# A change to a kernel

A Trainium2 kernel in raw Bass. Each change is traced through the code before it is run; then its result is given, and at the end why.

## The inputs

From the reference program:

~~~python
D_MODEL = 1024
BATCH = 1
SEQ = 256
DEPTH = 2
DEC_BATCH = 1
DEC_SEQ = 256
PAST_LEN = 128
N_EVEN = (DEPTH + 1) // 2
N_ODD = DEPTH // 2
ALPHA = (2.0 * DEPTH) ** 0.25
BETA = (8.0 * DEPTH) ** -0.25
LN_EPS = 1e-5
D_FF = 2816
CONV_W = 4
CONV_PAD_LEFT = 2
ML_WIDTH = D_MODEL
ML_HEADS = 4
ML_DH = ML_WIDTH // ML_HEADS
ML_QKV_BLOCK = 4
ML_NBLK = ML_WIDTH // ML_QKV_BLOCK
ML_CHUNK = 128
LRU_WIDTH = D_MODEL
LRU_BLOCKS = 16
LRU_BDIM = LRU_WIDTH // LRU_BLOCKS
LRU_C = 8.0
HG_HEADS = 8
HG_DH = 128
HG_WIDTH = HG_HEADS * HG_DH
HG_CHUNK = 16
RET_HEADS = 4
RET_DK = 256
RET_DV = 256
RET_QK_WIDTH = RET_HEADS * RET_DK
RET_WIDTH = RET_HEADS * RET_DV
RET_CHUNK = 128
ROPE_BASE = 10000.0
EVEN_SIZES = [ML_WIDTH, ML_WIDTH, LRU_WIDTH, LRU_WIDTH]
ODD_SIZES = [HG_WIDTH] * 5 + [RET_QK_WIDTH, RET_QK_WIDTH, RET_WIDTH, RET_WIDTH]
EVEN_IN = sum(EVEN_SIZES)
ODD_IN = sum(ODD_SIZES)
kernel_name = 'hybrid_bidir_mlstm_rglru_hgrn2_retnet_encoder'
~~~

The reference program's inputs, by name, type and shape:

~~~text
x_prompt: float32 [1, 256, 1024]
x_sample: float32 [1, 256, 1024]
ffn_a_w_in: float32 [2, 1024, 5632]
ffn_a_w_out: float32 [2, 2816, 1024]
ffn_b_w_in: float32 [2, 1024, 5632]
ffn_b_w_out: float32 [2, 2816, 1024]
ln_g: float32 [2, 3, 1024]
ln_b: float32 [2, 3, 1024]
ev_w_in: float32 [1, 1024, 4096]
ev_w_out: float32 [1, 2048, 1024]
ml_conv_w: float32 [1, 4, 1024]
ml_conv_b: float32 [1, 1024]
ml_wq: float32 [1, 256, 4, 4]
ml_wk: float32 [1, 256, 4, 4]
ml_wv: float32 [1, 256, 4, 4]
ml_w_ig: float32 [1, 2, 3072, 4]
ml_b_ig: float32 [1, 2, 4]
ml_w_fg: float32 [1, 2, 3072, 4]
ml_b_fg: float32 [1, 2, 4]
ml_norm_g: float32 [1, 1024]
lru_conv_w: float32 [1, 4, 1024]
lru_conv_b: float32 [1, 1024]
lru_w_a: float32 [1, 2, 16, 64, 64]
lru_b_a: float32 [1, 2, 1024]
lru_w_x: float32 [1, 2, 16, 64, 64]
lru_b_x: float32 [1, 2, 1024]
lru_lambda: float32 [1, 2, 1024]
od_w_in: float32 [1, 1024, 9216]
od_w_out: float32 [1, 2048, 1024]
hg_lb_logits: float32 [2, 1024]
hg_norm_g: float32 [1, 1024]
ret_norm_g: float32 [1, 1024]
~~~

## The kernel

This version passes the check below. Parts that the changes do not touch are left out, as marked.

~~~python
from contextlib import ExitStack
import concourse.bass as bass
import numpy as np
from concourse import mybir
F32 = mybir.dt.float32
F32R = mybir.dt.float32r
U8 = mybir.dt.uint8
ALU = mybir.AluOpType
ACT = mybir.ActivationFunctionType
P = 128
SEQS, L = 2, 256
T = SEQS * L
# ... lines 13 to 15 left out
KD = D // P
FF = 2816
FT = FF // P
# ... lines 19 to 24 left out
NH = 4
# ... lines 26 to 31 left out
SUB_POOL = (4, 5, 6, 7)
LOW_DVE = (4, 7)
LOW_POOL = tuple(k for k in range(KD) if k not in LOW_DVE)
YN = KD + 1
# ... lines 36 to 49 left out
def build(nc, a):
# ... lines 51 to 97 left out
    lt = at("sb_lt", [P, 4, T], F32, fa[0] - 4 * T * 4)
# ... lines 99 to 153 left out
    late = ha[0]
# ... lines 155 to 166 left out
    assert ra[0] <= late
    ra = [late]
# ... lines 169 to 175 left out
    def vc(name, i, n=1):
        return vec[:, bass.ds(VEC[name][0] + i, n)]
# ... lines 178 to 188 left out
    with ExitStack() as ctx:
        ps = ctx.enter_context(nc.psum_tensor("ps", [P, 8, T], F32))
        def sem(name):
            return ctx.enter_context(nc.semaphore("s_" + name))
        const_in, odd_in, out_done = sem("const_in"), sem("odd_in"), sem("out_done")
        x_in = [[sem(f"x_in{q}_{k}") for k in range(0, KD, 2)] for q in range(SEQS)]
        raw_in, bd_in = [sem("raw_in0"), sem("raw_in1")], sem("bd_in")
        hi_done, lo_done, w_used = sem("hi_done"), sem("lo_done"), sem("w_used")
        prep_d, prep_a = sem("prep_d"), sem("prep_a")
        step_done = sem("step_done")
        y_done, mean_mm, sum_done, sq_done = sem("y_done"), sem("mean_mm"), sem("sum_done"), sem("sq_done")
# ... lines 200 to 205 stand in the diff
        silu_done, glu_done, h_done = sem("silu_done"), sem("glu_done"), sem("h_done")
        um_zero, u_ev, c_lin, c_done, bd_done = sem("um_zero"), sem("u_ev"), sem("c_lin"), sem("c_done"), sem("bd_done")
        q_mm, q_ev = sem("q_mm"), sem("q_ev")
        rows_mm, grow_ev, f_mm, i_mm, neg_done, marg_mm = (
            sem(n) for n in ("rows_mm", "grow_ev", "f_mm", "i_mm", "neg_done", "marg_mm"))
        vt_mm, vt_ev = sem("vt_mm"), sem("vt_ev")
        rows_a, g_done, marg_done, thr_done, gT_mm, gT_ev = (
            sem(n) for n in ("rows_a", "g_done", "marg_done", "thr_done", "gT_mm", "gT_ev"))
        mb_mm, part_in, qk_mm, t_done, e_done, s_done = (
            sem(n) for n in ("mb_mm", "part_in", "qk_mm", "t_done", "e_done", "s_done"))
        scan_done, sum_out = sem("scan_done"), sem("sum_out")
        den_mm, abs_done, dmax_done, att_done, z_done = (
            sem(n) for n in ("den_mm", "abs_done", "dmax_done", "att_done", "z_done"))
        pv_mm, hv_done, hsq_done = (sem(n) for n in ("pv_mm", "hv_done", "hsq_done"))
        hvar_mm, hvar_in, hrstd_done = sem("hvar_mm"), sem("hvar_in"), sem("hrstd_done")
        mix_done = sem("mix_done")
        lzero, lu_ev, lx_done, lg_mm, gelu_done, lt_done = (
            sem(n) for n in ("lzero", "lu_ev", "lx_done", "lg_mm", "gelu_done", "lt_done"))
        la_done, lw_done, lsq_done, lix_done = (
            sem(n) for n in ("la_done", "lw_done", "lsq_done", "lix_done"))
        a_sig, a_i, a_q, a_kq, a_g, a_vt_mm, a_vt = (
            sem(n) for n in ("a_sig", "a_i", "a_q", "a_kq", "a_g", "a_vt_mm", "a_vt"))
        a_diag_mm, a_diag, a_cp, a_lv_mm, a_up, a_pred = (
            sem(n) for n in ("a_diag_mm", "a_diag", "a_cp", "a_lv_mm", "a_up", "a_pred"))
        a_off_mm, a_off, a_pv, a_sq, a_var, a_vin, a_rstd = (
            sem(n) for n in ("a_off_mm", "a_off", "a_pv", "a_sq", "a_var", "a_vin", "a_rstd"))
        r_q, r_k, rv_ev, rg_ev, rvt_mm, rvt_ev, rqk_mm, ratt_done, rz_ev, rz_done = (
            sem(n) for n in ("r_q", "r_k", "rv_ev", "rg_ev", "rvt_mm", "rvt_ev", "rqk_mm", "ratt_done", "rz_ev",
                             "rz_done"))
        rsq_done = sem("rsq_done")
        kinds = ["ffn", "even", "ffn", "ffn", "odd", "ffn"]
        own = {"ffn": IN_SLOTS, "even": EV_SLOTS, "odd": OD_SLOTS}
        outs = {"ffn": OUT_SLOTS, "even": KD, "odd": KD}
        stages = []
        for kind in kinds:
            n0 = sum(own[k] + outs[k] for k, _, _ in stages)
            stages.append((kind, n0, sum(k == "ffn" for k, _, _ in stages)))
# ... lines 243 to 255 left out
        def ev_before(n):
            seq = EV_SEQ[:n - 1 - 3 * KD]
            return seq[-1][0], sum(v[0] == seq[-1][0] for v in seq)
# ... lines 259 to 272 left out
        class Slot:
            def __init__(self, n0, i, per, j):
                self.half, self.par = n0 // 2 + (per // 2) * i + j // 2, j % 2
                self.n = 2 * self.half + self.par
        def part(q):
            return slice(q * L, (q + 1) * L)
        def upto(tiles, k):
            return sum(m <= k for m in tiles)
        MEAN_BANK, VAR_BANK = (6, 2), (7, 3)
        block = ctx.enter_context(nc.Block())
        @block.sync
        def _(sync):
            def load(src, kt, sl):
                sync.wait_ge(hi_done, sl.n + 1)
                sync.wait_ge(lo_done, sl.n + 1)
                sync.dma_start(raw[:, sl.par, 0:kt * P], src).then_inc(raw_in[sl.par], 16)
            def stream(w, first, n, kt, n0, begun=False):
                with sync.Fori(int(begun), n // 2) as i:
                    for j in range(2):
                        load(slot_of(w, first + 2 * i + j), kt, Slot(n0, i, 2, j))
            def slot_of(w, n):
                return w[bass.ds(n, 1), :, :].rearrange("a p c -> (a p) c")
            for q in range(SEQS):
                load(slot_of(a["w_in"], q), KD, Slot(0, 0, 2, q))
                for k in range(0, KD, 2):
                    sync.dma_start(x[:, k:k + 2, part(q)], a["x_in"][k:k + 2, :, part(q)].rearrange(
                        "k p t -> p k t")).then_inc(x_in[q][k // 2], 16)
            for kind, n0, fi in stages:
                if kind == "ffn":
                    stream(a["w_in"], fi * IN_SLOTS, IN_SLOTS, KD, n0, begun=n0 == 0)
                    stream(a["w_out"], fi * OUT_SLOTS, OUT_SLOTS, KH, n0 + IN_SLOTS)
                elif kind == "even":
# ... lines 305 to 331 left out
            for q in range(SEQS):
                m = SEQS * (len(stages) - 1) + q
                for k in range(KD):
                    if q == 1:
                        sync.wait_ge(x_act, len(BY_ACT) * m + k + 1)
                    elif k in BY_ACT:
# ... lines 338 to 340 left out
                    sync.dma_start(a["out"][k, :, part(q)], x[:, k, part(q)]).then_inc(out_done, 16)
            sync.wait_ge(out_done, 16 * KD * SEQS)
        @block.gpsimd
        def _(pool):
            pool.sem_inc(lo_done, 2)
            def lo(kt, sl):
                pool.wait_ge(hi_done, sl.n + 3)
                n = kt * P
                pool.tensor_tensor(wl[:, sl.par, 0:n], raw[:, sl.par, 0:n], wh[:, sl.par, 0:n].bitcast(F32),
                                   ALU.subtract).then_inc(lo_done, 1)
            def los(n, kt, n0, last, begun=False, ln=None):
                if begun:
                    lo(kt, Slot(n0, 0, 2, 2))
                with pool.Fori(int(begun), n // 2 - 1) as i:
                    for j in range(1, 3):
                        lo(kt, Slot(n0, i, 2, j))
                lo(kt, Slot(n0, n // 2 - 1, 2, 1))
                if last:
                    if ln is not None:
                        pool.wait_ge(sq_done, KD * ln + KD - 2)
                    lo(last, Slot(n0, n // 2 - 1, 2, 2))
            def low_of_x(n, q, tiles):
                g = SEQS * n + q
                for k in tiles:
                    pool.wait_ge(xh_done, KD * g + k + 1)
                    if n and k in BY_ACT:
                        pool.wait_ge(x_act, len(BY_ACT) * (g - SEQS) + upto(BY_ACT, k))
                    pool.tensor_tensor(xl[:, k, part(q)], x[:, k, part(q)], xh[:, k, part(q)].bitcast(F32),
                                       ALU.subtract).then_inc(xl_pool, 1)
# ... lines 370 to 377 stand in the diff
                low_of_x(0, q, LOW_POOL)
            pool.dma_start(con[:], a["con"][:, 0:NC - P]).then_inc(const_in, 16)
            pool.dma_start(mean_f[:], a["con"][:, NC - P:NC]).then_inc(const_in, 16)
            for t, name in ((vec, "vec"), (mask_f, "pmask"), (w4, "w4"), (wgs, "wgs"), (gb, "gb"), (sel, "sel"),
                            (wkr, "wkr"), (gsel, "gsel")):
                pool.dma_start(t[:], a[name]).then_inc(const_in, 16)
            for st, (kind, n0, fi) in enumerate(stages):
                more = st < len(stages) - 1
                if kind == "ffn":
                    los(IN_SLOTS, KD, n0, KH, begun=True)
                    los(OUT_SLOTS, KH, n0 + IN_SLOTS, 0)
                elif kind == "even":
# ... lines 390 to 402 left out
                    with pool.Fori(3 * KD // 2, EV_SLOTS // 2 - 1) as i:
# ... lines 404 to 407 left out
                    los(KD, KD, n0 + EV_SLOTS, KD if more else 0, ln=st)
                else:
                    los(OD_SLOTS, KD, n0, KD, begun=True)
                    los(KD, KD, n0 + OD_SLOTS, KD if more else 0, ln=st)
                centre(st)
                if more:
                    if kind == "ffn":
# ... lines 415 to 419 left out
                    low_of_x(st + 1, 0, LOW_POOL[3:] if kind == "ffn" else LOW_POOL[1:])
# ... lines 421 to 424 left out
        def _(pe):
            pe.sem_inc(w_used, 2)
            def proj_late(bank, kt, sl, rh, rl, between=()):
                pe.wait_ge(hi_done, sl.n + 3)
                out = ps[:, bank, :]
                for k in range(kt):
# ... lines 431 to 436 left out
                for k in range(kt):
                    mm = pe.matmul(out, wl[:, sl.par, k * P:k * P + P], rh(k), start=False, stop=k == kt - 1)
                mm.then_inc(w_used, 1)
            def proj(bank, kt, sl, rh, rl, start=True, stop=True, ks=None):
                first, end = ks or (0, kt)
# ... lines 442 to 445 left out
                for k in range(first, end):
# ... lines 447 to 449 left out
                    mm = pe.matmul(out, w_h, rl(k), start=False, stop=stop and k == kt - 1)
                if end == kt:
# ... lines 452 to 460 left out
            def pair(banks, sls, n, rest=None, after_ffn=True):
# ... lines 462 to 468 left out
                def mul(z, q, w, x_, k, start=False, stop=False):
                    return pe.matmul(out[z][:, part(q)], w[:, sls[z].par, k * P:(k + 1) * P], x_[:, k, part(q)],
# ... lines 471 to 475 left out
                    for z in range(2):
                        mm = mul(z, q, wh, xl, k)
                    return mm
                def first_high(q, k):
                    high_in(q, k)
                    high(0, q, k)
# ... lines 482 to 488 stand in the diff
                    for k in range(4):
                        first_high(0, k)
                    low_in(0, 0)
                    mul(0, 0, wh, xl, 0)
                    pe.wait_ge(hi_done, second.n + 3)
                    for k in range(4):
# ... lines 495 to 498 left out
                    for k in range(4, late):
                        first_high(0, k)
                        high(1, 0, k)
                else:
                    pe.wait_ge(hi_done, second.n + 3)
                    for k in range(late):
# ... lines 505 to 508 left out
                for k in range(late):
                    mul(1, 0, wl, xh, k)
                for k in range(late, KD):
# ... lines 512 to 514 left out
                for k in (3, 5, 6) if after_ffn else (1, 2, 3, 5, 6):
# ... lines 516 to 536 left out
            def ffn_in(fi, n0, st, rest, after_ffn):
                pe.wait_ge(glu_done, FT * fi + 1)
                pair((0, 1), (Slot(n0, 0, 4, 0), Slot(n0, 0, 4, 1)), st, rest, after_ffn)
# ... lines 540 to 542 left out
                with pe.Fori(1, FT // 2) as i:
# ... lines 544 to 547 left out
            def out_phase(ln, n0, kt, parts, second_half=None):
                per = len(parts)
                def tiles(i, first=False):
                    for b in range(2):
                        pe.wait_ge(y_done, YN * ln + (2 if first else 2 * i + b + 1))
                        for kh, (rh, rl) in enumerate(parts):
                            if first and b == 0 and kh == 1:
                                pe.wait_ge(*second_half)
                            if first and per == 1:
                                proj(4 + b, kt, Slot(n0, i, 2, b), rh(b == 0), rl, ks=(0, KD - HT))
                            else:
                                proj(4 + b, kt, Slot(n0, i, 2 * per, per * b + kh), rh(False), rl,
                                     start=kh == 0, stop=kh == per - 1)
                    if first and per == 1:
                        rh, rl = parts[0]
                        for b in range(2):
                            proj(4 + b, kt, Slot(n0, i, 2, b), rh(b == 0), rl, ks=(KD - HT, KD))
                def centre():
                    pe.wait_ge(centre_in, ln + 1)
                    pe.matmul(ps[:, 6, :], mean_r[:], xh[:, 0, :], start=True, stop=True).then_inc(mean_mm, 1)
                tiles(0, first=True)
                if per == 2:
                    centre()
                else:
                    rh, rl = parts[0]
                    for b in range(2):
                        pe.wait_ge(y_done, YN * ln + b + 3)
                        proj_late(4 + b, kt, Slot(n0, 1, 2, b), rh(False), rl, {2: centre} if b == 0 else {})
                last = KD // 2 - 1
                with pe.Fori(3 - per, last) as i:
                    tiles(i)
                pe.wait_ge(y_done, YN * ln + KD - 1)
                for kh, (rh, rl) in enumerate(parts):
                    proj(4, kt, Slot(n0, last, 2 * per, kh), rh(False), rl, start=kh == 0, stop=kh == per - 1)
                def late_half(kh, between):
                    sl, (rh, rl) = Slot(n0, last, 2 * per, per + kh), parts[kh]
                    out = ps[:, 5, part(0)]
                    pe.wait_ge(hi_done, sl.n + 3)
                    for k in range(kt):
                        w_h = wh[:, sl.par, k * P:k * P + P]
                        pe.matmul(out, w_h, rh(False)(k)[:, part(0)], start=False, stop=False)
                        pe.matmul(out, w_h, rl(k)[:, part(0)], start=False, stop=False)
                    pe.wait_ge(lo_done, sl.n + 3)
                    for k in range(kt):
                        if k == kt - 4:
                            between()
                        mm = pe.matmul(out, wl[:, sl.par, k * P:k * P + P], rh(False)(k)[:, part(0)], start=False,
# ... lines 595 to 608 left out
                S, Q, sq, x7 = lt[:, 0, :], lt[:, 1, :], lt[:, 2, :], x[:, KD - 1, :]
                def mean(q):
                    pe.wait_ge(y_done, YN * ln + KD + 2 + q)
                    sums(q, MEAN_BANK, x7, False).then_inc(mean_mm, 1)
                def variance(q):
                    pe.wait_ge(sq_done, KD * ln + KD - 1 + q)
                    sums(q, VAR_BANK, sq, False).then_inc(var_mm, 1)
                def both_sums():
                    pe.wait_ge(sum_done, (KD - 2) * (ln + 1))
                    pe.wait_ge(sq_done, KD * ln + KD - 2)
# ... lines 619 to 621 left out
                pe.wait_ge(y_done, YN * ln + KD)
# ... lines 623 to 629 left out
                pe.wait_ge(y_done, YN * ln + KD + 1)
# ... lines 631 to 636 left out
                if per == 1:
                    pe.wait_ge(sq_done, KD * ln + KD - 2)
                    sums(0, VAR_BANK, Q, True)
                variance(0)
                half(1, 0, 4, kt).then_inc(w_used, 1)
                if per == 2:
                    half(1, 1, 0, kt).then_inc(w_used, 1)
# ... lines 644 to 648 left out
            def head_var(c, bank, src):
                pe.wait_ge(rsq_done, c + 1)
                pe.wait_ge(hv_done, c + 1)
                pe.matmul(ps[:, bank, :], cn("mean_256"), src, start=True, stop=True).then_inc(hvar_mm, 1)
# ... lines 653 to 822 left out
            def odd(n0, st, rest):
# ... lines 824 to 834 left out
                def variance(h):
                    pe.wait_ge(a_sq, h + 1)
                    pe.matmul(ps[:, 3 if h < HG - 1 else 6, :], mean_r[:].bitcast(F32), hsq[:], start=True,
                              stop=True).then_inc(a_var, 1)
# ... lines 839 to 953 left out
                def squares(r):
                    pe.wait_ge(rsq_done, NH + r + 1)
                    pe.wait_ge(hv_done, NH + r + 1)
                    pe.matmul(ps[:, 7, :], cn("mean_256"), rq[:, r % 2, 0, :], start=True, stop=True).then_inc(hvar_mm, 1)
# ... lines 958 to 967 left out
                squares(0)
# ... lines 969 to 972 left out
                for r in range(1, NH):
                    c, more = NH + r, r < NH - 1
# ... lines 975 to 978 left out
                    if more:
# ... lines 980 to 984 left out
                    if more:
# ... lines 986 to 990 left out
                    squares(r)
                    if more:
# ... lines 993 to 998 left out
            for st, (kind, n0, fi) in enumerate(stages):
                if kind == "ffn":
                    ffn_in(fi, n0, st, rest, st == 0 or stages[st - 1][0] == "ffn")
# ... lines 1002 to 1027 left out
        def _(act):
            def split(kt, sl):
                act.wait_ge(raw_in[sl.par], 16 * (sl.half + 1))
                act.wait_ge(w_used, sl.n + 1)
                act.activation(wh[:, sl.par, 0:kt * P], raw[:, sl.par, 0:kt * P], ACT.Copy).then_inc(hi_done, 1)
# ... lines 1033 to 1036 left out
            def constants():
                act.wait_ge(const_in, 16 * 10)
                act.activation(mean_r[:], mean_f[:], ACT.Copy).then_inc(mean_r_in, 1)
# ... lines 1040 to 1048 left out
            def ffn(fi, n0, nxt, ln):
                def tile(i, b, after, begun=False):
                    if not begun:
                        split(KD, Slot(n0, i, 4, 2 * b + 1))
                    split(after, Slot(n0, i, 4, 2 * b + 2))
# ... lines 1054 to 1057 left out
                tile(0, 1, KD)
                with act.Fori(1, FT // 2 - 1) as i:
                    tile(i, 0, KD)
                    tile(i, 1, KD)
                tile(FT // 2 - 1, 0, KD)
                tile(FT // 2 - 1, 1, KH)
                if ln == 0:
# ... lines 1065 to 1081 stand in the diff
                    act.wait_ge(mean_mm, 3 * ln + 2 + q)
                    act.activation(lt[:, 0, part(q)], ps[:, MEAN_BANK[q], part(q)], ACT.Square).then_inc(msq_done, 1)
                def last(q):
                    act.wait_ge(y_done, YN * ln + KD + 2 + q)
                    act.activation(lt[:, 2, part(q)], x[:, KD - 1, part(q)], ACT.Square).then_inc(sq_done, 1)
                def log(q):
                    act.wait_ge(var_in, SEQS * ln + q + 1)
                    act.activation(lt[:, 3, part(q)], lt[:, 3, part(q)], ACT.Ln).then_inc(rstd_done, 1)
                def rstd(q):
                    m = SEQS * ln + q
                    act.wait_ge(rstd_done, 2 * m + 1)
                    act.activation(ps[:, VAR_BANK[q], part(q)], lt[:, 3, part(q)], ACT.Exp, scale=-0.5).then_inc(rstd_done, 1)
                def tile(q, k):
                    m = SEQS * ln + q
                    x_k, h_k, b = x[:, k, part(q)], xh[:, k, part(q)], vc("ln_b", ln * KD + k)
                    if k in BY_ACT or not more and q == 1:
                        act.wait_ge(scaled, KD * m + k + 1)
                        if more:
                            act.activation(h_k, x_k, ACT.Identity, bias=b).then_inc(xh_done, 1)
                            act.wait_ge(xh_done, KD * (m + SEQS) + k + 1)
                        act.activation(x_k, x_k, ACT.Identity, bias=b).then_inc(x_act, 1)
# ... lines 1103 to 1113 stand in the diff
                    split(KD, Slot(stages[ln + 1][1], 0, 2, 0 if ffn_ else 1))
                for k in range(KD):
                    tile(0, k)
                    if k == 3 and ffn_ and more:
                        split(KD, Slot(stages[ln + 1][1], 0, 2, 1))
# ... lines 1119 to 1132 stand in the diff
                ln_and_exp()
                act.wait_ge(hvar_in, c + 1)
                act.activation(r, r, ACT.Ln).then_inc(hrstd_done, 1)
                act.wait_ge(hrstd_done, 2 * c + 1)
                act.activation(r, r, ACT.Exp, scale=-0.5).then_inc(hrstd_done, 1)
            def even(n0):
                def sl(j):
                    return Slot(n0, 0, 2, j)
                def query_out(t):
                    act.wait_ge(q_mm, t + 1)
                    act.activation(q_all[:, t, :], ps[:, Q_BANK, :], ACT.Copy, scale=1.0 / 16.0).then_inc(q_ev, 1)
                def value_out(t):
                    act.wait_ge(vt_mm, t + 1)
                    v = vT[:, :, t * P:(t + 1) * P]
                    if t >= KD - 2:
                        act.activation(v, blocks(ps[:, v_bank(t), :]), ACT.Copy).then_inc(vt_ev, 1)
                        return
                    act.activation(v.rearrange("p b (i c) -> p i b c", i=2),
                                   ps[:, 2:0:-1, 0:NB * 64].rearrange("p i (b c) -> p i b c", b=NB),
                                   ACT.Copy).then_inc(vt_ev, 1)
# ... lines 1153 to 1173 left out
                def lru_in(t):
# ... lines 1175 to 1179 left out
                    act.activation(lum[:, :, 2:2 + L], seqs(ps[:, 1, :]), ACT.Copy).then_inc(lu_ev, 1)
# ... lines 1181 to 1191 left out
                def inner_in(t):
# ... lines 1193 to 1195 left out
                    elif t >= 2:
                        act.wait_ge(vt_mm, t - 1)
                        act.wait_ge(c_lin, t - 1)
                    act.activation(um[:, t % 2, :, 2:2 + L], seqs(ps[:, 0, :]), ACT.Copy).then_inc(u_ev, 1)
                split(KD, sl(2))
                lru_in(0)
                split(KD, sl(3))
                inner_in(0)
                split(KD, sl(4))
                lru_in(1)
                silu(0)
                split(KD, sl(5))
# ... lines 1208 to 1213 left out
                def row_copies():
                    act.wait_ge(rows_mm, 1)
                    act.activation(grow[:], ps[:, 6, 0:L], ACT.Copy).then_inc(grow_ev, 1)
                    query_out(KD - 1)
                for t in range(1, KD):
# ... lines 1219 to 1221 left out
                    split(KD, sl(ev_m(t) + 2))
                    if last:
                        split(KD, sl(ev_g(t) + 2))
                        gelu(t)
                    else:
                        lru_in(t + 1)
                        split(KD, sl(ev_u(t + 1) + 2))
# ... lines 1229 to 1265 left out
                act.activation(gT[:], ps[:, 5, 0:SB * P].rearrange("p (b r) -> p b r", b=SB)[:, :, 0:ROWS],
                               ACT.Copy).then_inc(gT_ev, 1)
# ... lines 1268 to 1270 left out
                for h in range(NH):
# ... lines 1272 to 1291 left out
                    act.activation(q_all[:, HT * h:HT * h + HT, :], ps[:, 4:6, :], ACT.Square).then_inc(hsq_done, 1)
                    act.activation(k_all[:, HT * h:HT * h + HT, :], ps[:, 4:6, :], ACT.Copy).then_inc(hv_done, 1)
                head_rstd(NH - 1, rs[:])
            def odd(n0):
# ... lines 1296 to 1299 left out
                def value(h):
# ... lines 1301 to 1303 left out
                    act.activation(hi_[:], ps[:, 3, :], ACT.Copy).then_inc(a_i, 1)
# ... lines 1305 to 1329 left out
                def mix(h):
# ... lines 1331 to 1333 left out
                    act.activation(hvt[:], blocks(ps[:, 3, :]), ACT.Copy).then_inc(a_vt, 1)
                    for l in range(LEVELS):
# ... lines 1336 to 1343 left out
                        act.activation(halves(KQ_l, 1 << l)[1], halves(Up[:], 1 << l)[1], ACT.Copy).then_inc(a_cp, 1)
                        if l == 0:
                            ahead(od_slot(h, 0))
                        elif l == 2:
                            ahead(od_slot(h, 1))
                            act.activation(rv[:], ps[:, 4, :], ACT.Copy).then_inc(rv_ev, 1)
# ... lines 1350 to 1353 left out
                        elif l == 4:
                            ahead(od_slot(h, 3))
                            act.activation(gst[:, h, :], ps[:, 3, :], ACT.Copy).then_inc(rg_ev, 1)
                            act.wait_ge(rvt_mm, h + 1)
                            act.activation(vst[:, h, :, :], blocks(ps[:, 4, :]), ACT.Copy).then_inc(rvt_ev, 1)
# ... lines 1359 to 1370 left out
                    act.activation(hat[:, 1, :, :], blocks(ps[:, 5, :]), ACT.Copy).then_inc(a_off, 1)
# ... lines 1372 to 1378 left out
                    act.activation(hsq[:], ps[:, 7, :], ACT.Square).then_inc(a_sq, 1)
# ... lines 1380 to 1383 left out
                def ret(r):
                    c, more = NH + r, r < NH - 1
# ... lines 1386 to 1392 left out
                    act.activation(rq[:, r % 2, :, :], o, ACT.Square).then_inc(hsq_done, 1)
                    act.activation(rhv[:], o, ACT.Copy).then_inc(hv_done, 1)
# ... lines 1395 to 1402 left out
            split(KD, Slot(0, 0, 2, 0))
            for q in range(SEQS):
                for k in range(KD):
                    act.wait_ge(x_in[q][k // 2], 16)
                    act.activation(xh[:, k, part(q)], x[:, k, part(q)], ACT.Copy).then_inc(xh_done, 1)
                if q == 0:
                    split(KD, Slot(0, 0, 2, 1))
            for st, (kind, n0, fi) in enumerate(stages):
                more = st < len(stages) - 1
                if kind == "ffn":
                    ffn(fi, n0, more, st)
                elif kind == "even":
                    even(n0)
                    out_splits(n0 + EV_SLOTS, KD, more, st, KD)
                else:
                    odd(n0)
                    out_splits(n0 + OD_SLOTS, KD, more, st, KD, 2)
                layer_norm(st, kind)
        @block.vector
        def _(dve):
            steps = [0]
            def step(ins, n=None):
                steps[0] += 1
                ins.then_inc(step_done, 1)
                dve.wait_ge(step_done, steps[0] + loop[0])
            loop = [0]
            class passes:
                def __init__(self, var, n, per):
                    self.var, self.n, self.per = var, n, per
                def __enter__(self):
                    loop[0], self.at = self.per * self.var, steps[0]
                def __exit__(self, *_):
                    assert steps[0] - self.at == self.per, (steps[0] - self.at, self.per)
                    steps[0] += self.per * (self.n - 1)
                    loop[0] = 0
            def constants():
# ... lines 1439 to 1444 left out
                dve.tensor_scalar(hbias[:], vec[:, bass.ds(VEC["b_a"][0], 4 * KD)], 0.5, None, ALU.mult)
# ... lines 1446 to 1464 left out
            def ffn(fi, n0):
                n_ = FT // 2
                with dve.Fori(0, n_) as i, passes(i, n_, 2):
                    for b in range(2):
# ... lines 1469 to 1474 left out
                        hh_j = hh[:, bass.ds(j, 1), :].rearrange("p a t -> p (a t)")
                        step(dve.tensor_copy(hh_j, hf[:, b, :]))
                        dve.tensor_tensor(hl[:, bass.ds(j, 1), :].rearrange("p a t -> p (a t)"), hf[:, b, :],
                                          hh_j.bitcast(F32), ALU.subtract).then_inc(h_done, 1)
            def residual(ln, n0, per):
                S, Q, sq = (lt[:, k, :] for k in range(3))
                c = ps[:, 6, :]
                def done(i, k):
                    return Slot(n0, i, 2 * per, per * (k + 1) - 1).n + 3
                for k in range(2):
                    dve.wait_ge(w_used, done(0, k))
                    if per == 2:
# ... lines 1487 to 1489 left out
                    ins.then_inc(y_done, 1)
                dve.wait_ge(mean_mm, 3 * ln + 1)
                dve.wait_ge(y_done, YN * ln + 4)
# ... lines 1493 to 1495 left out
                dve.tensor_tensor(sq, x[:, 0, :], x[:, 0, :], ALU.mult)
                step(dve.tensor_tensor(Q, x[:, 1, :], x[:, 1, :], ALU.mult))
                dve.tensor_tensor(Q, Q, sq, ALU.add).then_inc(sq_done, 1)
                def from_c(x_k):
                    if per == 2:
                        return dve.scalar_tensor_tensor(x_k, x_k, ALPHA, c, ALU.mult, ALU.subtract)
                    return dve.tensor_tensor(x_k, x_k, c, ALU.subtract)
                def add(x_k, b, used):
                    dve.wait_ge(w_used, used)
                    dve.tensor_tensor(x_k, x_k, ps[:, 4 + b, :], ALU.add).then_inc(y_done, 1)
                def sums(x_k, k):
# ... lines 1507 to 1517 stand in the diff
                        step(from_c(x_k))
# ... lines 1519 to 1525 stand in the diff
                sums(x[:, last - 1, :], last - 1)
            def layer_norm(ln, kind, slots):
                ffn_, more = kind == "ffn", ln < len(stages) - 1
                own_, zero = KD - len(SUB_POOL), ps[:, VAR_BANK[0], part(1)]
                def last(q):
                    x7 = x[:, KD - 1, part(q)]
                    if q == 0:
                        dve.wait_ge(half_mm, ln + 1)
                    else:
                        dve.wait_ge(w_used, slots + 2)
                    dve.tensor_tensor(x7, x7, ps[:, 5 - q, part(q)], ALU.add).then_inc(y_done, 1)
                def variance(q):
# ... lines 1538 to 1547 stand in the diff
                    if k in SUB_POOL and (q == 0 or not more):
                        dve.wait_ge(sub_pool, len(SUB_POOL) * (ln + q) + k + 1 - own_)
                    else:
                        dve.wait_ge(sub_done, (own_ + KD) * ln + own_ * q + k + 1)
                    dve.scalar_tensor_tensor(x_k, x_k, vc("ln_g", ln * KD + k), ps[:, VAR_BANK[q], part(q)],
                                             ALU.mult, ALU.mult).then_inc(scaled, 1)
                    if k in BY_DVE and (more or q == 0):
                        dve.wait_ge(scaled, KD * m + k + 1)
                        dve.scalar_tensor_tensor(x_k, x_k, vc("ln_b", ln * KD + k), zero, ALU.add,
                                                 ALU.add).then_inc(x_dve, 1)
                def low(q, k):
# ... lines 1559 to 1568 stand in the diff
                    if k == (6 if ffn_ else 0):
# ... lines 1570 to 1581 stand in the diff
                for k in range(KD):
                    tile(1, k)
                    if k == LOW_DVE[0] + 2:
                        low(1, LOW_DVE[0])
                low(1, LOW_DVE[1])
                dve.wait_ge(scaled, KD * (SEQS * ln + 2))
            def low_of_x(n, q, k):
# ... lines 1589 to 1592 left out
                dve.tensor_tensor(xl[:, k, part(q)], x[:, k, part(q)], xh[:, k, part(q)].bitcast(F32),
# ... lines 1594 to 1597 left out
            def head_norm(c, v, r, g, tile, z_, yh, yl):
# ... lines 1599 to 1604 left out
                y_h = yh[:, bass.ds(tile, HT), :]
                step(dve.tensor_copy(y_h, v))
                dve.tensor_tensor(yl[:, bass.ds(tile, HT), :], v, y_h.bitcast(F32),
                                  ALU.subtract).then_inc(mix_done, 1)
            def square_sum(c, sq):
                dve.wait_ge(hsq_done, c + 1)
                dve.tensor_tensor(sq[:, 0, :], sq[:, 0, :], sq[:, 1, :], ALU.add).then_inc(rsq_done, 1)
            def conv(src, dst, w, b, t):
                for j in range(4):
                    wj = vc(w, KD * j + t)
                    if j:
                        ins = dve.scalar_tensor_tensor(dst[:], src[:, :, j:j + L], wj, dst[:], ALU.mult, ALU.add)
                    elif b:
                        ins = dve.tensor_scalar(dst[:], src[:, :, 0:L], wj, vc(b, t), ALU.mult, ALU.add)
                    else:
                        ins = dve.tensor_scalar(dst[:], src[:, :, 0:L], wj, None, ALU.mult)
# ... lines 1621 to 1623 left out
            def even(n0):
# ... lines 1625 to 1733 left out
                for h in range(NH):
                    for d, E in enumerate((Ef, Eb)):
                        dve.wait_ge(mb_mm, 4 * h + 3 + d)
                        for q in range(SEQS):
                            own_, other = (0, 1) if d == 0 else (1, 0)
                            row = CW * (2 * d + q) + h
                            full, part = gT[:, own_, row:row + 1], gT[:, other, row:row + 1]
# ... lines 1741 to 1787 left out
            def odd(n0):
# ... lines 1789 to 1805 left out
                def variance(h):
                    dve.wait_ge(a_var, h + 1)
                    dve.tensor_scalar(hrs[:], ps[:, 3 if h < HG - 1 else 6, :], EPS, None, ALU.add).then_inc(a_vin, 1)
# ... lines 1809 to 1886 left out
                def ret(r):
                    c, more = NH + r, r < NH - 1
# ... lines 1889 to 1919 left out
            dve.sem_inc(y_done, 2)
# ... lines 1921 to 1971 left out
def _layout(v):
# ... lines 1973 to 1980 left out
    ffn = [(v["ffn_a_w_in"][0], v["ffn_a_w_out"][0]), (v["ffn_b_w_in"][0], v["ffn_b_w_out"][0]),
# ... lines 1982 to 2042 left out
~~~

## The check

Each version is built for the chip and then run in the instruction-level simulator with its race detector on. The run must end, and the outputs must be finite and agree with the reference within bounds. A version can fail by a data race, a semaphore race, a deadlock, NaN or inf, wrong values, a read of memory that it has not written, or a refusal by the build. The simulator fills memory that was never written with NaN and refuses most reads of bytes that still belong to an earlier tile.

## Change 1, to the kernel above

~~~diff
--- before.py
+++ after.py
@@ -200,6 +200,7 @@
         centre_in, mean_r_in = sem("centre_in"), sem("mean_r_in")
         var_mm, var_in, rstd_done = sem("var_mm"), sem("var_in"), sem("rstd_done")
         half_mm = sem("half_mm")
+        mix_sq = sem("mix_sq")
         msq_done, mean_ev, sub_done, sub_pool = sem("msq_done"), sem("mean_ev"), sem("sub_done"), sem("sub_pool")
         x_dve, x_act, xh_done, xl_pool, xl_dve = (sem(n) for n in ("x_dve", "x_act", "xh_done", "xl_pool", "xl_dve"))
         scaled = sem("scaled")
@@ -370,8 +371,9 @@
             def centre(ln, q=0):
                 pool.wait_ge(mean_ev, ln + q + 1)
                 pool.wait_ge(sq_done, KD * ln + KD - 1 + q)
+                mean = lt[:, 3 - q, part(1 - q)]
                 for k in SUB_POOL:
-                    pool.tensor_tensor(x[:, k, part(q)], x[:, k, part(q)], lt[:, 1, part(q)],
+                    pool.tensor_tensor(x[:, k, part(q)], x[:, k, part(q)], mean,
                                        ALU.subtract).then_inc(sub_pool, 1)
             for q in range(SEQS):
                 lo(KD, Slot(0, 0, 2, q))
@@ -482,7 +484,7 @@
                     mul(0, q, wl, xh, k)
                     if q == 0 and rest and k in rest:
                         rest[k]()
-                late = KD - 1 if after_ffn else 3
+                late = KD - 1
                 pe.wait_ge(hi_done, first.n + 3)
                 pe.wait_ge(lo_done, first.n + 3)
                 if after_ffn:
@@ -1065,17 +1067,31 @@
                     constants()
                 out_splits(n0 + IN_SLOTS, KH, False, ln)
             def out_splits(n0, kt, nxt, ln, n=OUT_SLOTS, begun=1):
+                def squares(k):
+                    act.wait_ge(y_done, YN * ln + k + 3)
+                    act.wait_ge(sq_done, KD * ln + k - 1)
+                    act.activation(lt[:, 2, :], x[:, bass.ds(k, 1), :].rearrange("p a t -> p (a t)"), ACT.Square).then_inc(
+                        mix_sq, 1)
+                mixer = n == KD
                 for j in range(begun, 5):
                     split(kt, Slot(n0, 0, 2, j))
                     if j == n // KD + 1:
                         act.wait_ge(y_done, YN * ln + 3)
                         act.activation(xh[:, 0, :], x[:, 0, :], ACT.Copy).then_inc(centre_in, 1)
+                if mixer:
+                    squares(2)
                 with act.Fori(2, n // 2 - 1) as i:
-                    split(kt, Slot(n0, i, 2, 1))
-                    split(kt, Slot(n0, i, 2, 2))
+                    for j in range(1, 3):
+                        split(kt, Slot(n0, i, 2, j))
+                        if mixer:
+                            squares(2 * i + j - 2)
                 split(kt, Slot(n0, n // 2 - 1, 2, 1))
+                if mixer:
+                    squares(KD - 3)
                 if nxt:
                     split(KD, Slot(n0, n // 2 - 1, 2, 2))
+                if mixer:
+                    squares(KD - 2)
             def layer_norm(ln, kind):
                 ffn_, more = kind == "ffn", ln < len(stages) - 1
                 def square(q):
@@ -1103,11 +1119,17 @@
                     elif more:
                         act.wait_ge(x_dve, len(BY_DVE) * m + upto(BY_DVE, k))
                         act.activation(h_k, x_k, ACT.Copy).then_inc(xh_done, 1)
+                def mean(q):
+                    act.wait_ge(mean_mm, 3 * ln + 2 + q)
+                    if q:
+                        act.wait_ge(var_mm, SEQS * ln + 1)
+                    act.activation(lt[:, 3 - q, part(1 - q)], ps[:, MEAN_BANK[q], part(q)], ACT.Copy).then_inc(mean_ev, 1)
                 ln_and_exp()
+                if not ffn_:
+                    act.wait_ge(sq_done, KD * ln + KD - 2)
                 last(0)
+                mean(0)
                 square(0)
-                act.wait_ge(var_mm, SEQS * ln + 1)
-                act.activation(lt[:, 1, part(0)], ps[:, MEAN_BANK[0], part(0)], ACT.Copy).then_inc(mean_ev, 1)
                 log(0)
                 rstd(0)
                 if more:
@@ -1119,14 +1141,13 @@
                     if k == (3 if ffn_ else 0):
                         last(1)
                     if k == (4 if ffn_ else 1):
+                        if not more:
+                            mean(1)
                         square(1)
                     if k == 6:
                         log(1)
                     if k == 7:
                         rstd(1)
-                if not more:
-                    act.wait_ge(var_mm, SEQS * ln + 2)
-                    act.activation(lt[:, 1, part(1)], ps[:, MEAN_BANK[1], part(1)], ACT.Copy).then_inc(mean_ev, 1)
                 for k in range(KD):
                     tile(1, k)
             def head_rstd(c, r):
@@ -1507,11 +1528,16 @@
                     dve.wait_ge(y_done, YN * ln + k + 3)
                     dve.wait_ge(sum_done, (KD - 2) * ln + k - 1)
                     dve.tensor_tensor(S, S, x_k, ALU.add).then_inc(sum_done, 1)
-                    dve.wait_ge(sq_done, KD * ln + k - 1)
-                    step(dve.tensor_tensor(sq, x_k, x_k, ALU.mult))
+                    if per == 2:
+                        dve.wait_ge(sq_done, KD * ln + k - 1)
+                        step(dve.tensor_tensor(sq, x_k, x_k, ALU.mult))
+                    else:
+                        dve.wait_ge(mix_sq, mixers + k - 1)
                     dve.tensor_tensor(Q, Q, sq, ALU.add).then_inc(sq_done, 1)
                 n_ = KD // 2 - 2
-                with dve.Fori(0, n_) as i, passes(i, n_, 4):
+                mixers = (KD - 3) * sum(k != "ffn" for k in kinds[:ln])
+                dve.memset(ps[:, VAR_BANK[0], part(1)], 0.0)
+                with dve.Fori(0, n_) as i, passes(i, n_, 4 if per == 2 else 2):
                     for b in range(2):
                         k = 2 * i + b + 2
                         x_k = x[:, bass.ds(k, 1), :].rearrange("p a t -> p (a t)")
@@ -1519,7 +1545,6 @@
                         add(x_k, b, done(i, b + 2))
                         sums(x_k, k)
                 last = KD - 1
-                dve.memset(ps[:, VAR_BANK[0], part(1)], 0.0)
                 from_c(x[:, last - 1, :])
                 step(from_c(x[:, last, :]))
                 add(x[:, last - 1, :], 0, done(n_, 2))
@@ -1538,10 +1563,14 @@
                     m = SEQS * ln + q
                     dve.wait_ge(msq_done, m + 1)
                     dve.wait_ge(var_mm, m + 1)
+                    if q:
+                        dve.wait_ge(sub_pool, len(SUB_POOL) * (ln + 1))
                     dve.scalar_tensor_tensor(lt[:, 3, part(q)], ps[:, VAR_BANK[q], part(q)], EPS, lt[:, 0, part(q)],
                                              ALU.add, ALU.subtract).then_inc(var_in, 1)
                 def sub(q, k):
                     x_k = x[:, k, part(q)]
+                    if k == 0:
+                        dve.wait_ge(mean_mm, 3 * ln + 2 + q)
                     dve.tensor_tensor(x_k, x_k, ps[:, MEAN_BANK[q], part(q)], ALU.subtract).then_inc(sub_done, 1)
                 def tile(q, k):
                     m, x_k = SEQS * ln + q, x[:, k, part(q)]
@@ -1559,10 +1588,9 @@
                     if more:
                         low_of_x(ln + 1, q, k)
                 last(0)
-                variance(0)
-                dve.wait_ge(mean_ev, ln + 1)
                 for k in range(own_):
                     sub(0, k)
+                variance(0)
                 dve.wait_ge(rstd_done, 2 * (SEQS * ln) + 2)
                 for k in range(KD):
                     tile(0, k)
@@ -1570,12 +1598,13 @@
                         last(1)
                     if k == 5 and not ffn_:
                         variance(1)
+                for k in range(own_):
+                    sub(1, k)
                 if ffn_:
                     variance(1)
-                if not more:
-                    dve.wait_ge(mean_ev, ln + 2)
-                for k in range(KD if more else own_):
-                    sub(1, k)
+                if more:
+                    for k in range(own_, KD):
+                        sub(1, k)
                 low(0, LOW_DVE[0])
                 low(0, LOW_DVE[1])
                 dve.wait_ge(rstd_done, 2 * (SEQS * ln + 1) + 2)
~~~

### Trace

1. Hunks in order.
- H1: new semaphore `mix_sq`.
- H2: Pool `centre` reads its mean from `lt[:, 3 - q, part(1 - q)]`.
- H3: PE `pair`: `late = KD - 1` also after a mixer stage.
- H4: ACT `out_splits`: new `squares(k)` writes `lt[:, 2, :]`, waits `y_done`, `sq_done`, increments `mix_sq`; mixer stages only.
- H5: ACT `layer_norm`: new `mean(q)` copies bank 6 or 2 into `lt`; a new `sq_done` wait; `mean(0)` now precedes `square(0)` and has no `var_mm` wait.
- H6: ACT `mean(1)` moves before `square(1)` in the last stage.
- H7: DVE `sums` takes `sq` from ACT when `per == 1`, waiting `mix_sq`; new base `mixers`; the memset of bank 7 `part(1)` moves before the loop; `passes` count 2.
- H8: the old memset is removed.
- H9: DVE `variance(1)` waits `sub_pool`; `sub(q, 0)` waits `mean_mm`.
- H10, H11: DVE subs move before `variance`; both `mean_ev` waits are removed.

2. Constants. `x` is tiled by `KD`, with model width 1024 and `P` = 128, so KD = 8, YN = 9, `n_` = 2, `own_` = 4. Mixer stages are ln = 1 and ln = 4; they call `out_splits(..., KD)`, so `mixer` is true. For the ffn, `per` = 2 and `n // KD + 1` fits `OUT_SLOTS` = 16, so `mixer` is false there.

3. H4, increments of `mix_sq` per mixer stage. `squares(2)` runs first. The loop `Fori(2, n // 2 - 1)` is `Fori(2, 3)`, so i = 2 only, giving `squares(3)` and `squares(4)`. Then `squares(KD - 3)` = 5 and `squares(KD - 2)` = 6. That is k = 2..6, five increments, equal to `KD - 3`.

4. H7, waits on `mix_sq`. DVE `sums` runs k = 2, 3 (i = 0), 4, 5 (i = 1), and `last - 1` = 6. The wait is `mixers + k - 1`. At ln = 1, `mixers` = 0, so the waits are 1..5. At ln = 4, `mixers` = 5 × 1 = 5, so the waits are 6..10. Each wait names exactly the increment of `squares(k)`. One engine increments, so no other increment can meet it.

5. H4, `sq` between ACT and DVE. Can ACT overwrite `sq` before the previous add has read it? `squares(k)` waits `sq_done >= KD * ln + k - 1`. The first `Q, Q, sq` add gives 8ln+1, and `sums(k)` gives 8ln+k. So k = 2 waits for the first add and k = 6 waits for `sums(5)`. `y_done >= YN * ln + k + 3` is the value `sums` itself uses for tile k. The DVE add of tile k follows `mix_sq` of tile k, which followed the add of k−1, so `Q` is ordered through ACT although the `step` is gone. `last(0)` writes `lt[:, 2, part(0)]` after the new wait for 8ln+6, which is `sums(6)`. The DVE read of `x_k` into `S` and the ACT read are both SBUF reads.

6. H4, deadlock? With n0 as base, `split` of slot n needs `w_used >= n + 1`, meaning slot n−2 is consumed. ACT order: splits up to 4, sq2, split 5, sq3, split 6, sq4, split 7, sq5, split 8, sq6. Tile k uses slot k. sq2 needs tile 2 added, which needs slot 2, already split. sq3 needs slot 3, and PE's tile 3 waits `y_done` 9ln+4, given before the loop. Tile 4 waits for add(2), and tile 5 for add(3), which follows `sums(2)` and so sq2, issued before split 5. Tile 6 waits 9ln+7, add(4), which follows `sums(3)` and sq3. Split 7 needs slot 5 consumed, and tile 5 needs add(3), which holds by then. Split 8 needs slot 6 consumed, which needs only add(4). Pool's `lo(last)` waits 8ln+6, which needs sq6, and sq6 needs only add(6). The chain has no cycle. `passes`: the body holds `step(from_c(x_k))` once per b, two steps for `per == 1`, so the assert holds.

7. H2, H5, new home of the mean. `mean(0)` writes `lt[:, 3, part(1)]`, and Pool reads it after `mean_ev >= ln + 1`. The next writer is DVE `variance(1)`, which now waits `sub_pool >= 4 * (ln + 1)`, all four Pool subtractions. The previous stage's `rstd(1)` read these bytes on ACT, many cross-engine waits earlier. `mean(1)` writes `lt[:, 2, part(0)]` after `var_mm >= 2ln + 1`, the matmul that read `sq` `part(0)`. Both SBUF uses are closed.

8. H7, the moved memset of bank 7 `part(1)`. Its earlier readers are the previous stage's DVE `zero` reads and mixer users of bank 7, all upstream of the out projection that `residual` waits on through `w_used`. PE's `sums(0, VAR_BANK, Q, True)` waits `sq_done` 8ln+6, a later DVE instruction. `sums` writes by q, and q = 1 goes to bank 3, so the zero survives.

9. H3. With `after_ffn` false, `for k in range(late)` now covers 0..6 and `range(late, KD)` covers 7. The bodies and their waits are left out. The printed lines show the same tiles covered once.

10. H9, H10, bank 6 for q = 0. Passing code: DVE ran `variance(0)`, waiting `msq_done >= m + 1`, then `dve.wait_ge(mean_ev, ln + 1)`, and only then `sub(0, k)`. Both ACT reads of `ps[:, MEAN_BANK[0], part(0)]` had finished. Now, at ln = 0, `sub(0, 0)` waits only `mean_mm >= 2`, PE's `mean(0)`. ACT's `mean(0)` and `square(0)` wait on that same value and read the same bank. Does anything else order the two readers? DVE's preceding `last(0)` waits `half_mm` from PE. `msq_done` is waited in `variance(0)`, now after the four subs. `mean_ev` is now waited only by Pool. ACT's `mean(0)` waits nothing from DVE beyond `y_done` in `last(0)`, which precedes the subs. So four DVE reads and two ACT reads of bank 6, on all 128 partitions, are unordered and are released by one increment.

11. Is read against read a fault? The Trainium skill, PSUM — Partial Sum Buffer, states that two different engines on one bank and quadrant at once raise a collision error, a ScalarE read with a VectorE read included, and that colliding readers mostly get wrong data. The pair of step 10 is therefore a PSUM bank conflict, first met in the layer norm of stage 0.

12. H11, bank 2 for q = 1. `sub(1, 0..3)` now waits `mean_mm >= 3ln + 3` and, for ffn stages, runs before `variance(1)` and its `msq_done` wait. ACT's `square(1)` reads bank 2 after the same value. ACT reaches it after `tile(0, 4)`, while DVE is finishing its q = 0 tiles, and no DVE wait before the subs names it. In the last stage `mean(1)` joins, its `mean_ev` wait having been removed. This is a second conflict of the same kind, later in stage 0.

13. Weighing. The `mix_sq` counts, the `sq` hand-over, the slot chain and the moved mean all close. The missing order between ACT and DVE on bank 6 holds on every schedule and arises at ln = 0, before any mixer code or the changed `late` runs. The values read are complete, since both readers follow `mean_mm`, so a detector that ignored read pairs would let this version through. The forecast is a data race, a PSUM bank conflict on bank 6 between `sub(0, k)` and ACT's `mean(0)` and `square(0)`.

Verdict before the run: it fails with a data race (chance of passing: 24 in 100).

### Result

The version failed with a data race.

~~~text
PsumBankConflict: PSUM bank conflict (core 0): Activation READ(ps) and the earlier DVE READ(ps) both use PSUM bank 6, partitions 0-31, and nothing orders them: the earlier instruction is DVE instruction #132 and engine Activation is only synchronized with DVE instructions through #128.
Prior Instruction I-13109 : DVE TensorTensor out=[dt.float32@sb_x_51_set+1536:[[4096, 128], [1, 256]]] in=[dt.float32@sb_x_51_set+1536:[[4096, 128], [1, 256]], dt.float32@ps_set+3072:[[4096, 128], [1, 256]]] op=AluOpType.subtract  update:S[s_sub_done]++1
Current Instruction I-10758 : ACT Activation wait:S[s_mean_mm]>=2 out=[dt.float32@sb_lt_77_set+1792:[[2048, 128], [1, 256]]] in=[dt.float32@ps_set+3072:[[4096, 128], [1, 256]], 0, 1, 0] func=ActivationFunctionType.Copy  update:S[s_mean_ev]++1
~~~

## Trying a fix

Step 10 found this: DVE #132, the bank 6 subtraction, and ACT's `mean_ev` copy both follow `mean_mm` >= 2, and Activation is synchronized with DVE only through #128. Step 12 found its bank 2 twin. A repair must order both ACT reads before `sub(q, 0)`; `msq_done` does so.

~~~diff
--- before.py
+++ after.py
@@ -1571,5 +1571,5 @@
                     x_k = x[:, k, part(q)]
                     if k == 0:
-                        dve.wait_ge(mean_mm, 3 * ln + 2 + q)
+                        dve.wait_ge(msq_done, SEQS * ln + q + 1)
                     dve.tensor_tensor(x_k, x_k, ps[:, MEAN_BANK[q], part(q)], ALU.subtract).then_inc(sub_done, 1)
                 def tile(q, k):
~~~

`square(q)` follows `mean(q)` on ACT and itself waits for `mean_mm`, so its increment 2ln+q+1 covers the matmul and both ACT reads. The subtractions still precede `variance`. No cycle appears: `square(0)` needs only `last(0)`, and `square(1)` needs DVE tiles and `last(1)`, all issued before the wait. The remaining risk is a second fault hidden in the mixer stages, in left-out lines around `late`, the moved memset or the slot chain. Chance of passing: 81 in 100.

The patched version passed the check.

The run confirms that one `msq_done` wait orders ACT's reads of banks 6 and 2 before `sub(q, 0)`; nothing ran on a chip. For q = 1 there are two such reads only in the last stage, since `mean(1)` runs only there. It cures the fault and gives up the overlap of ACT's reads with the subtractions, which still precede `variance` where the change put them. "`square(0)` needs only `last(0)`" is false: in mixer stages ACT also waits `sq_done >= KD * ln + KD - 2`, met earlier. "The subtractions still precede `variance`" is too broad: in mixer stages `variance(1)` comes before every `sub(1, k)`, and in ffn stages before the last it comes before `sub(1, 4)` to `sub(1, 7)`. "Must" is too strong as well: the rule asks only that the readers be ordered, in either direction. No hunk was tested alone.

## Why change 1 failed

The rule comes from the message and from the Trainium skill, PSUM — Partial Sum Buffer: two engines on one bank and quadrant at once collide, read against read included, with an error status and mostly wrong data. In the passing kernel the `msq_done` wait in `variance(0)` and `dve.wait_ge(mean_ev, ln + 1)` put both ACT reads first. A chip would be harmed wherever the reads overlap (not run).

The trace in hindsight. Steps 10 and 11 decided it, and they hold. The message names one of step 10's pairs and settles step 13's doubt: the detector counts read pairs. Step 12's conflict on bank 2 was not reported, since the run stopped earlier; the patched version orders that bank with the same line. Step 1 is too broad on H10 and H11: `variance(1)` still precedes all the q = 1 subtractions in mixer stages, and those of k = 4 to 7 in ffn stages before the last. Steps 2, 6, 8 and 9 rested partly on left-out lines (`D`, `OUT_SLOTS`, `proj`, PE's `sums`, the `late` loop bodies); the patched version keeps that code and passed in the simulator.

To carry over. When a ScalarE or VectorE read of PSUM is moved earlier or made to wait on the matmul's semaphore, list the other engines' accesses, reads included, to that bank in the same 32-partition quadrants, and check that waits still order each of them against the moved read. A shared wait on the producer does not order two readers.
